# A change to a kernel

A Trainium2 kernel in Tile. Each change is traced through the code before it is run; then its result is given, and at the end why.

## The inputs

From the reference program:

~~~python
D_MODEL = 1024
BATCH = 1
SEQ = 1024
DEPTH = 1
DEC_BATCH = 1
DEC_SEQ = 1024
PAST_LEN = 128
HEAD_DIM = 64
N_HEADS_A = D_MODEL // (2 * HEAD_DIM)
N_HEADS_B = D_MODEL // (2 * HEAD_DIM)
N_KV_B = N_HEADS_B // 4
WIDTH_A = N_HEADS_A * HEAD_DIM
WIDTH_B = N_HEADS_B * HEAD_DIM
MIX_WIDTH = WIDTH_A + WIDTH_B
KV_WIDTH_B = N_KV_B * HEAD_DIM
IN_COLS = 3 * WIDTH_A + WIDTH_B + 2 * KV_WIDTH_B
IN_SPLITS = (WIDTH_A, 2 * WIDTH_A, 3 * WIDTH_A, 3 * WIDTH_A + WIDTH_B, 3 * WIDTH_A + WIDTH_B + KV_WIDTH_B)
DILATED_PATTERNS = ((128, 1), (512, 4), (2048, 16))
N_MEM = 256
N_HEADS_MEM = 4
HEAD_DIM_MEM = D_MODEL // N_HEADS_MEM
D_FF = 2816
CONV_W = 3
GRID_W = 64
ROPE_THETA = 10000.0
Q_BLOCK = 128
LN_EPS = 1e-5
RMS_EPS = 1e-6
kernel_name = 'hybrid_dilated_axial_gqa_encoder'
_first_inputs = setup_inputs
_narrow_inputs = setup_inputs
~~~

The reference program's inputs, by name, type and shape:

~~~text
x_prompt: float32 [1, 1024, 1024]
x_sample: float32 [1, 1024, 1024]
mem_prompt: float32 [1, 256, 1024]
mem_sample: float32 [1, 256, 1024]
w_in: float32 [1, 1024, 2304]
q_norm_g: float32 [1, 64]
k_norm_g: float32 [1, 64]
out_norm_a: float32 [1, 512]
out_norm_b: float32 [1, 512]
w_o: float32 [1, 1024, 1024]
ln1_g: float32 [1, 1024]
ln1_b: float32 [1, 1024]
wc_q: float32 [1, 1024, 1024]
wc_k: float32 [1, 1024, 1024]
wc_v: float32 [1, 1024, 1024]
wc_o: float32 [1, 1024, 1024]
ln2_g: float32 [1, 1024]
ln2_b: float32 [1, 1024]
w_up: float32 [1, 1024, 5632]
conv_w: float32 [1, 3, 2816]
conv_b: float32 [1, 2816]
w_down: float32 [1, 2816, 1024]
ln3_g: float32 [1, 1024]
ln3_b: float32 [1, 1024]
~~~

## The kernel

This version passes the check below. Parts that the changes do not touch are left out, as marked.

~~~python
import itertools
import math
from contextlib import ExitStack
import numpy as np
import concourse.bass as bass
import concourse.tile as tile
from concourse import mybir
F32 = mybir.dt.float32
F32R = mybir.dt.float32r
AF = mybir.ActivationFunctionType
ALU = mybir.AluOpType
X = mybir.AxisListType.X
D = 1024
T = 1024
NT = 8
NMEM = 256
DFF = 2816
NFF = DFF // 128
ALPHA = 2.0 ** 0.25
# ... lines 20 to 26 left out
def shape_constants():
    f = np.float32
    pos = np.arange(T)
# ... lines 30 to 38 left out
    ident = np.eye(128, dtype=f)
# ... lines 40 to 43 left out
    phase = phase.reshape(2, 128, 256).transpose(1, 0, 2)
    band = np.zeros((128, 3, 256), f)
    for j, (i, t0) in enumerate(((0, 0), (1, 64), (7, 768))):
        tq = 128 * i + np.arange(128)[:, None]
        m, rl = np.divmod(np.arange(256)[None, :], 64)
        r, l = np.divmod(rl, 16)
        tk = t0 + 64 * m + 4 * l + r
        band[:, j] = np.where(np.abs(tq - tk) <= 64, f(0), f(BIG))
    return {
        "tabs": np.ascontiguousarray(tabs.reshape(NT, 128, 8, 64).transpose(1, 0, 2, 3)),
        "ident": ident,
        "phase": np.ascontiguousarray(phase),
        "band": np.ascontiguousarray(band),
    }
def bcast_rows(ap, n):
    return bass.AP(tensor=ap.tensor, offset=ap.offset, ap=[[0, 128], [1, n]])
class Trunk:
    def __init__(self, ctx, tc, a, taps=None):
        self.ctx, self.tc, self.nc, self.a = ctx, tc, tc.nc, a
        self.taps = taps or {}
        nc = self.nc
        P = lambda name, bufs=1, **k: ctx.enter_context(tc.tile_pool(name=name, bufs=bufs, **k))
        self.dram = P("dram", 1, space=bass.MemoryType.DRAM)
        self.const = P("const")
        self.resid = P("resid", 2, side="right")
        self.raw = P("raw", 3, side="right")
        self.small = P("small", 4, side="right")
        self.psum = P("psum", 2, space=bass.MemoryType.PSUM)
        self.flip = 0
    def pA(self):
        return self.psum.tile([128, 1024], F32, name="pS")
    def pT(self):
        return self.psum.tile([128, 512], F32, name="pT")
    def pO(self):
        return self.psum.tile([128, 512], F32, name="pO")
    def pB(self):
        self.flip ^= 1
        return self.pT() if self.flip else self.pO()
    def copy(self, out, in_, scale=None):
        if scale is None:
            self.nc.scalar.activation(out, in_, AF.Copy)
        else:
            self.nc.scalar.activation(out, in_, AF.Copy, scale=scale)
    def split(self, hi, lo, src):
        self.copy(hi, src)
        self.dve_mark = self.nc.vector.tensor_sub(lo, src, hi.bitcast(F32))
    def wsplit(self, hi, lo, raw, act=False, dve=False):
        nc = self.nc
        if act:
            self.copy(hi, raw)
        else:
            nc.gpsimd.tensor_scalar(hi, raw, 1.0, 0.0, op0=ALU.mult, op1=ALU.add)
        return (nc.vector if dve else nc.gpsimd).tensor_sub(lo, raw, hi.bitcast(F32))
    def mm3(self, out, sh, sl, mh, ml, start, stop):
        mm = self.nc.tensor.matmul
        mm(out, sh, mh, start=start, stop=False)
        mm(out, sh, ml, start=False, stop=False)
        mm(out, sl, mh, start=False, stop=stop)
    def dma(self, out, in_, more=False):
        with ExitStack() as es:
            for i in ([self.sp_last] if self.sp_last else []) + ([self.hold.pop(0)] if self.hold and not more else []):
                es.enter_context(self.tc.issue_after(i.ins))
            self.sp_last = self.nc.sync.dma_start(out, in_)
    def rpow(self, out, ms, _=None):
        self.nc.gpsimd.tensor_tensor(out, ms, self.neghalf[:, :1].to_broadcast(list(ms.shape)), op=ALU.pow)
    def constants(self):
        nc, a, const = self.nc, self.a, self.const
        self.ident = const.tile([128, 128], F32, name="ident")
        nc.scalar.dma_start(self.ident, a["ident"])
        self.neghalf = const.tile([128, 1], F32, name="neghalf")
        nc.vector.memset(self.neghalf, -0.5)
    def conv_constants(self):
        nc, a, const = self.nc, self.a, self.const
        cw = const.tile([128, 128], F32, name="cw")
        nc.vector.memset(cw, 0.0)
        for j in range(3):
            nc.sync.dma_start(cw[j * NFF:(j + 1) * NFF], a["conv_w"][0, j].rearrange("(f c) -> f c", c=128))
        nc.sync.dma_start(cw[3 * NFF:4 * NFF], a["conv_b"][0].rearrange("(f c) -> f c", c=128))
        p = self.pB()
        nc.tensor.transpose(p[:, :128], cw, self.ident)
        self.cwt = const.tile([128, 4, NFF], F32, name="cwt")
        nc.vector.tensor_copy(self.cwt.rearrange("p j f -> p (j f)"), p[:, :4 * NFF])
    def mem_in(self, xl):
        nc, a = self.nc, self.a
        mm = [self.resid.tile([128, 2, 2, 2, 512], F32R, name="mT", tag="res") for _ in range(2)]
        self.mT = mT = [mm[i // 2][:, i % 2] for i in range(4)]
        for i in range(4):
            m = xl.tile([128, 2, 512], F32, name="xt")
            nc.sync.dma_start(m, a["memT"][:, 2 * i:2 * i + 2])
            self.split(mT[i][:, :, 0], mT[i][:, :, 1], m)
    def cross_prep(self, G, U):
        nc, a, tc = self.nc, self.a, self.tc
        with ExitStack() as es:
            P = lambda name, bufs, side="left": es.enter_context(
                tc.tile_pool(name=name, bufs=bufs, side=side, reuse_waits="tile"))
            ev = P("cev", 8)
            wp = [P(f"cwp{i}", 1) for i in range(4)]
            kp = P("ckt", 6)
# ... lines 142 to 144 left out
            def colblock(w, dt):
                r = self.raw.tile([128, 8, 128], F32, name="raw")
                nc.sync.dma_start(r, a[w][0].rearrange("(k p) c -> p k c", p=128)[:, :, dt * 128:(dt + 1) * 128])
                return r
            def proj(w, dt, scale):
                r = colblock(w, dt)
                t = next(wp).tile([128, 2, 8, 128], F32R, name="wcs")
                self.wsplit(t[:, 0], t[:, 1], r)
                p = self.pB()
                for k in range(8):
                    mk = mT[k // 2]
                    self.mm3(p, t[:, 0, k], t[:, 1, k], mk[:, k % 2, 0], mk[:, k % 2, 1], k == 0, k == 7)
                o = kp.tile([128, 2, 512], F32R, name="kvT")
                self.copy(o[:, 0], p, scale)
                nc.vector.scalar_tensor_tensor(o[:, 1], p, scale, o[:, 0].bitcast(F32),
                                               op0=ALU.mult, op1=ALU.subtract)
                return o
            for h in range(4):
                kt, wq = [], []
                for d in range(2):
                    dt = 2 * h + d
                    kt.append(proj("wc_k", dt, -0.0625))
                    r = self.raw.tile([128, D], F32, name="raw")
                    self.marks.append(nc.sync.dma_start(r, a["wc_qT"][dt * 128:(dt + 1) * 128]))
                    t = next(wp).tile([128, 2, 1024], F32R, name="wcs")
                    self.split(t[:, 0], t[:, 1], r)
                    wq.append(t)
                for k in range(8):
                    p = self.pB()
                    c = slice(k * 128, k * 128 + 128)
                    for d in range(2):
                        self.mm3(p, wq[d][:, 0, c], wq[d][:, 1, c], kt[d][:, 0], kt[d][:, 1], d == 0, d == 1)
                    o = ev.tile([128, 512], F32, name="gev", tag="cev")
                    if k % 2:
                        self.copy(o, p)
                    else:
                        nc.vector.tensor_copy(o, p)
                    cs = slice((h % 2) * 256, (h % 2) * 256 + 256)
                    for g in range(2):
                        nc.sync.dma_start(G[g][h // 2, k, :, cs], o[:, g * 256:(g + 1) * 256])
            for h in range(4):
                vt, wo = [], []
                for d in range(2):
                    dt = 2 * h + d
                    vt.append(proj("wc_v", dt, 1.0))
                    r = self.raw.tile([128, D], F32, name="raw")
                    self.marks.append(nc.sync.dma_start(r, a["wc_o"][0, dt * 128:(dt + 1) * 128]))
                    t = next(wp).tile([128, 2, 1024], F32R, name="wcs")
                    self.wsplit(t[:, 0], t[:, 1], r)
                    wo.append(t)
                for g in range(2):
                    for mt in range(2):
                        c = slice(g * 256 + mt * 128, g * 256 + mt * 128 + 128)
                        for n in range(2):
                            ns = slice(n * 512, n * 512 + 512)
                            p = self.pB()
                            for d in range(2):
                                self.mm3(p, vt[d][:, 0, c], vt[d][:, 1, c],
                                         wo[d][:, 0, ns], wo[d][:, 1, ns], d == 0, d == 1)
                            o = ev.tile([128, 512], F32, name="uev", tag="cev")
                            if n:
                                self.copy(o, p)
                            else:
                                nc.vector.tensor_copy(o, p)
                            self.last_out = nc.sync.dma_start(U[g][n, h * 2 + mt], o)
    def transpose_to(self, t8, k0, src, n):
        nc = self.nc
        p = self.pA()
        for k in range(n):
            nc.tensor.transpose(p[:, k * 128:(k + 1) * 128], src[:, k * 128:(k + 1) * 128], self.ident)
        v = p[:, :n * 128].rearrange("p (k c) -> p k c", k=n)
        self.split(t8[:, 0, k0:k0 + n], t8[:, 1, k0:k0 + n], v)
    def wload(self, src, n=512, fast=0, kps=range(4), after=None, tiles=None):
        out = []
        for kp in kps:
            r = self.raw.tile([128, 2, n], F32, name="raw")
            with self.tc.issue_after(after.ins) if after else ExitStack():
                self.w_dma = self.nc.sync.dma_start(r, src(kp))
            t = tiles[kp] if tiles else self.wts.tile([128, 2, 2, n], F32R, name="wts")
            self.wsplit(t[:, :, 0], t[:, :, 1], r, fast > 0, fast > 1 or (fast == 1 and kp % 2 == 0))
            out.append(t)
        return out
    def gemm(self, out, t8, w, ks=range(8)):
        for k in ks:
            wk = w[k // 2]
            self.mm3(out, t8[:, 0, k], t8[:, 1, k], wk[:, k % 2, 0], wk[:, k % 2, 1], k == 0, k == 7)
    def phase_in(self, g, S, tabd):
# ... lines 232 to 234 left out
        es = ExitStack()
        P = lambda name, bufs=1, side="right": es.enter_context(
            self.tc.tile_pool(name=name, bufs=bufs, side=side, reuse_waits="tile"))
        xl, tabp, wk, vs, t1p = P("xl", 2, "left"), P("tabs"), P("rope", 2), P("vs", 3), P("t1p", 4)
        xT = []
        def x_in(ct):
            xt = xl.tile([128, 8, 128], F32, name="xt")
            t8 = self.t8.tile([128, 2, 8, 128], F32R, name="t8")
            n = 2 if g == 0 and ct == 0 else 1
            for j in range(n):
                k = slice(j * 8 // n, (j + 1) * 8 // n)
                nc.sync.dma_start(xt[:, k], xd[ct, :, k])
                if g == 0 and ct in (1, 3):
                    self.wsplit(t8[:, 0, k], t8[:, 1, k], xt[:, k])
                else:
                    self.split(t8[:, 0, k], t8[:, 1, k], xt[:, k])
            xT.append(t8)
        tabs = tabp.tile([128, NT, 8, 64], F32, name="tabs")
        def load_tabs():
# ... lines 254 to 256 left out
            with self.tc.issue_after(self.w_dma.ins):
                for j in range(0, NT, 2):
                    nc.sync.dma_start(tabs[:, j:j + 2], a["tabs"][:, j:j + 2])
            for q, gn in ((0, "q_norm_g"), (1, "k_norm_g")):
# ... lines 261 to 263 left out
                nc.gpsimd.tensor_mul(c, c, gt[:, None, :].to_broadcast([128, NT, 64]))
                sv = s.rearrange("p t (a b e) -> p t a b e", a=2, b=2)
                gv = gt.rearrange("p (a b e) -> p a b e", a=2, b=2)
                for aa in range(2):
                    for b in range(2):
                        nc.gpsimd.tensor_mul(sv[:, :, aa, b], sv[:, :, aa, b],
                                             gv[:, None, aa, 1 - b].to_broadcast([128, NT, 16]))
            nc.sync.dma_start(tabd, tabs)
        def rope(p, nh, ct, tab, half):
            nb = 64 // (2 * half)
            pv = p.rearrange("p (h b s e) -> p h b s e", h=nh, b=nb, s=2)
            t1 = t1p.tile([128, 512], F32, name="t1")[:, :nh * 64]
            t2 = wk.tile([128, 512], F32, name="t2")[:, :nh * 64]
# ... lines 277 to 279 left out
            tv = t2.rearrange("p (h b s e) -> p h b s e", h=nh, b=nb, s=2)
# ... lines 281 to 287 left out
        def headnorm(p, t1, nh):
            sq = wk.tile([128, 512], F32, name="t2")[:, :nh * 64]
# ... lines 290 to 294 left out
            tv = t1.rearrange("p (h e) -> p h e", h=nh)
            nc.gpsimd.tensor_mul(tv, tv, ss[:, :, None].to_broadcast([128, nh, 64]))
        def va_out(p, ct):
            v = t1p.tile([128, 512], F32, name="t1")
# ... lines 299 to 306 left out
        def qk_out(t1, n, dst, ct, perm):
# ... lines 308 to 312 left out
            if perm:
                p = p.rearrange("p (k l r) -> p k l r", l=16, r=4)
                hi, lo = [v[:, l].rearrange("p k (m r l) -> p (k m) l r", m=2, r=4) for l in range(2)]
            else:
                p = p.rearrange("p (k c) -> p k c", k=n)
                hi, lo = v[:, 0], v[:, 1]
# ... lines 319 to 321 left out
        todo = []
        for ch in range(5):
# ... lines 324 to 329 left out
            first = []
            if ch == 0:
# ... lines 332 to 339 left out
                if g == 0:
                    first = [self.pB() for _ in range(4)]
# ... lines 342 to 345 left out
                w4 = self.resid.tile([128, 4, 2, 2, 256], F32R, name="res")
# ... lines 347 to 349 left out
            for ct in range(NT):
# ... lines 351 to 361 left out
                elif ch == 3:
                    t1 = rope(p, 8, ct, 4, 16)
                    headnorm(p, t1, 8)
                    todo.append((t1, 4, S["qb"], ct, False))
                else:
                    t1 = rope(p[:, :128], 2, ct, 6, 16)
# ... lines 368 to 380 left out
    def attention(self, g, S):
        nc, a = self.nc, self.a
        es = ExitStack()
        P = lambda name, bufs=1: es.enter_context(
            self.tc.tile_pool(name=name, bufs=bufs, reuse_waits="tile"))
# ... lines 386 to 406 left out
        gain = {}
        def gain_loads():
            for nme in ("out_norm_a", "out_norm_b"):
                gain[nme] = gn.tile([128, 512], F32, name=nme)
                self.dma(gain[nme], bcast_rows(a[nme], 512))
        o1s = self.resid.tile([128, 8, 512], F32, name="res")
        o2s = self.resid.tile([128, 8, 512], F32, name="res")
# ... lines 414 to 434 left out
        def a_loads(h):
# ... lines 436 to 444 left out
            hs = slice(h * 64, h * 64 + 128)
# ... lines 446 to 452 left out
        def a_unit(h, kind, u):
            e = {}
            def qk():
# ... lines 456 to 472 left out
                for n in range(4):
                    i = 4 * u + n
                    m = phase[:, i % 2] if kind == 0 else band[:, 0 if i == 0 else (2 if i == 7 else 1)]
                    nc.vector.tensor_tensor_reduce(out=s[:, n], in0=p[:, n * 256:(n + 1) * 256], in1=m,
                                                   scale=1.0, scalar=3.0e38, op0=ALU.add, op1=ALU.min,
# ... lines 478 to 482 left out
            def tp():
                s = e["s"]
                pt = e["pt"] = ptp.tile([128, 4, 2, 128], F32, name="pta", tag="pt")
                for half in range(2):
                    p = self.pT()
                    for c in range(4):
                        nc.tensor.transpose(p[:, c * 128:(c + 1) * 128],
                                            s[:, half * 2 + c // 2, (c % 2) * 128:(c % 2) * 128 + 128], self.ident)
                    o = pt[:, 2 * half:2 * half + 2].rearrange("p a b c -> p (a b c)")
                    if half:
                        nc.vector.tensor_copy(o, p)
                    else:
                        self.copy(o, p)
            def pv1():
                pt = e["pt"]
                po = self.pO()
                hs = slice((h % 2) * 64, (h % 2) * 64 + 64)
                for n in range(4):
                    i = 4 * u + n
                    for j in range(2):
                        if kind == 0:
                            v = hd[h]["v1"][:, 2 * (i // 2) + j, hs]
                        else:
                            v = hd[h]["v2"][:, 7 + j if i == 0 else (9 + j if i == 7 else i - 1 + j), hs]
                        nc.tensor.matmul(po[:, n * 64:(n + 1) * 64], pt[:, n, j], v, start=j == 0, stop=j == 1)
                dst = o1s if kind == 0 else o2s
                nc.vector.tensor_copy(dst[:, 4 * u:4 * u + 4, h * 64:(h + 1) * 64],
                                      po[:, :256].rearrange("p (t e) -> p t e", t=4))
            def pv2():
                pass
            return qk, tp, pv1, pv2
        cmb = {}
        def combine_head():
            o1v = S["o1"].rearrange("(l r) c -> l r c", r=4)
            s1v = S["s1"].rearrange("(l r) c -> l r c", r=4)
# ... lines 518 to 521 left out
            nc.sync.dma_start(st1n.rearrange("p t s h -> p t (s h)"), S["s1"].rearrange("(t p) c -> p t c", p=128))
# ... lines 523 to 534 left out
        def rmsnorm(o, gn):
            self.rmsnorm(o, gn, nm.tile([128, 512], F32, name="rsq"), sm.tile([128, 1], F32, name="rss"))
        def combine(ct):
            o1 = nm.tile([128, 512], F32, name="o1n")
            nc.sync.dma_start(o1, S["o1"][ct * 128:(ct + 1) * 128])
            v1_ = o1.rearrange("p (h e) -> p h e", h=8)
            v2_ = o2s[:, ct].rearrange("p (h e) -> p h e", h=8)
            with self.tc.issue_after(self.pool_mark.ins), self.tc.issue_after(self.dve_mark.ins):
                combine_rows(ct, o1, v1_, v2_)
        def combine_rows(ct, o1, v1_, v2_):
            nc.gpsimd.tensor_mul(v1_, v1_, cmb["w1"][:, ct, :, None].to_broadcast([128, 8, 64]))
            nc.vector.tensor_mul(v2_, v2_, cmb["w2"][:, ct, :, None].to_broadcast([128, 8, 64]))
            nc.gpsimd.tensor_add(o2s[:, ct], o2s[:, ct], o1)
            rmsnorm(o2s[:, ct], gain["out_norm_a"])
        bd = {}
        def b_loads(kv):
            if kv == 0:
                bd["v"] = slot(v2p).tile([128, 8, 2, 128], F32R, name="v2")
                self.dma(bd["v"].bitcast(F32), S["vb"].rearrange("(t p) h u e -> p t h (u e)", p=128))
                bd["ob"] = self.resid.tile([128, 8, 512], F32, name="res")
            bd["ks", kv] = k_load(S["kb"], kv)
        def b_q(h):
            bd["qs", h] = q_load(S["qb"], h)
        def b_unit(cp, h, cc):
            ct = 2 * cp + cc
            key = (cp, h)
            def qk():
# ... lines 562 to 564 left out
                p = self.pA()
                for n in range(2):
                    ns = slice(n * 512, n * 512 + 512)
                    for hl in range(2):
                        nc.tensor.matmul(p[:, ns], q[:, ct * 128:(ct + 1) * 128], ks[:, hl, ns],
# ... lines 570 to 573 left out
                nc.scalar.activation(s, p, AF.Exp, bias=mn, scale=-1.0, accum_out=bd["den", key][:, cc:cc + 1])
            def tp():
                s = bd.pop(("s", ct, h))
                if cc == 0:
                    bd["pt", key] = [ptp.tile([128, 8, 2, 128], F32R, name="ptb", tag="pt") for _ in range(2)]
                hi, lo = bd["pt", key]
                for half in range(2):
                    p = self.pT()
                    for c in range(4):
                        k = half * 4 + c
                        nc.tensor.transpose(p[:, c * 128:(c + 1) * 128], s[:, k * 128:(k + 1) * 128], self.ident)
                    kk = slice(half * 4, half * 4 + 4)
                    psplit(hi[:, kk, cc], lo[:, kk, cc], p, half == 1 and (cp, h) < (3, 5))
            def pv1():
                if cc == 0:
                    return
                hl = bd.pop(("pt", key))
                po = self.pO()
# ... lines 592 to 596 left out
                self.copy(ot[:64, 1], po[64:, :256])
                nc.vector.tensor_add(ot[:64, 0], po[:64, :256], ot[:64, 1])
            def pv2():
                if cc == 0:
                    return
                ot = bd.pop(("ot", key))
                rd = sm.tile([128, 2], F32, name="rd")
                nc.vector.reciprocal(rd, bd.pop(("den", key)))
                po = self.pO()
                for c in range(2):
                    nc.tensor.transpose(po[:, c * 64:(c + 1) * 64], ot[:64, 0, c * 128:(c + 1) * 128], self.ident[:64, :64])
                ob = bd["ob"]
                nc.vector.tensor_mul(ob[:, 2 * cp:2 * cp + 2, h * 64:(h + 1) * 64],
                                     po[:, :128].rearrange("p (t e) -> p t e", t=2),
                                     rd[:, :, None].to_broadcast([128, 2, 64]))
                if h == 7 and cp < 3:
                    for c in range(2):
                        rmsnorm(ob[:, 2 * cp + c], gain["out_norm_b"])
            return qk, tp, pv1, pv2
        units, hooks = [], {}
        def at(i, f, *args):
            hooks.setdefault(i, []).append((f, args))
# ... lines 619 to 628 left out
        for ct in range(NT):
# ... lines 630 to 634 left out
        for i in range(n + 4):
            for f, args in hooks.get(i, []):
                f(*args)
# ... lines 638 to 645 left out
        es.close()
        return o2s, bd["ob"]
    def rmsnorm(self, o, gn, sq, ss):
        nc = self.nc
        nc.scalar.activation(sq, o, AF.Square, accum_out=ss)
        nc.vector.tensor_scalar(ss, ss, 1.0 / 512, RMS_EPS, op0=ALU.mult, op1=ALU.add)
        self.rpow(ss, ss)
        nc.vector.scalar_tensor_tensor(o, o, ss, gn, op0=ALU.mult, op1=ALU.mult)
    def ln_load(self, i):
        nc, a = self.nc, self.a
        g = self.lnp.tile([128, D], F32, name="lng")
        b = self.lnp.tile([128, D], F32, name="lnb")
        nc.sync.dma_start(g, bcast_rows(a[f"ln{i}_g"], D))
        nc.sync.dma_start(b, bcast_rows(a[f"ln{i}_b"], D))
        return g, b
    def layernorm(self, y, gb, cut=0):
        nc = self.nc
        mv = self.small.tile([128, 2], F32, name="bmv")
        rs = self.small.tile([128, 2], F32, name="brs")
        st = self.small.tile([128, 2, 6], F32, name="bst")
        for j in range(2):
            nc.vector.bn_stats(st[:, j], y[:, j * 512:(j + 1) * 512])
        nc.vector.bn_aggr(mv, st)
        nc.vector.tensor_scalar_add(rs[:, 0:1], mv[:, 1:2], LN_EPS)
        self.rpow(rs[:, 0:1], rs[:, 0:1])
        l, r = slice(0, cut), slice(cut, D)
        if cut:
            nc.vector.scalar_tensor_tensor(y[:, l], y[:, l], mv[:, 0:1], gb[0][:, l],
                                           op0=ALU.subtract, op1=ALU.mult)
        nc.vector.tensor_scalar(rs[:, 1:2], mv[:, 0:1], rs[:, 0:1], -1.0, op0=ALU.mult, op1=ALU.mult)
        nc.scalar.activation(y[:, r], y[:, r], AF.Identity, bias=rs[:, 1:2], scale=rs[:, 0:1])
        last = nc.gpsimd.tensor_mul(y[:, r], y[:, r], gb[0][:, r])
        if cut:
            last = nc.gpsimd.tensor_add(y[:, r], y[:, r], gb[1][:, r])
            nc.vector.scalar_tensor_tensor(y[:, l], y[:, l], rs[:, 0:1], gb[1][:, l], op0=ALU.mult, op1=ALU.add)
# ... lines 681 to 692 stand in the diff
        self.dma(gain, bcast_rows(a["out_norm_b"], 512))
        gb = self.ln_load(1)
# ... lines 695 to 701 stand in the diff
            self.transpose_to(t8, 4, ob[:, ct], 4)
            mT.append(t8)
        for ct in range(2):
            m_t(ct)
# ... lines 706 to 717 stand in the diff
                p = self.pB()
                self.gemm(p, mT[ct], w)
                nc.vector.scalar_tensor_tensor(yt(ct)[:, ns], xr, ALPHA, p, op0=ALU.mult, op1=ALU.add)
# ... lines 721 to 743 stand in the diff
                f(*args)
        pT = [[], []]
        for n in range(2):
            w = self.wload(lambda kp: G[g][n, 2 * kp:2 * kp + 2].rearrange("k p c -> p k c"), fast=1)
            for ct in range(NT):
                if ct % 2 == 0:
                    pp = self.t8.tile([128, 2, 2, 4, 128], F32R, name="t8")
                    pT[n] += [pp[:, 0], pp[:, 1]]
                p = self.pB()
# ... lines 753 to 759 stand in the diff
                    nc.scalar.activation(s[:, js], p[:, js], AF.Exp, bias=mn[:, j:j + 1], scale=-1.0,
                                         accum_out=den[:, j:j + 1])
                nc.vector.reciprocal(den, den)
                sv = s.rearrange("p (h k) -> p h k", h=2)
                nc.gpsimd.tensor_mul(sv, sv, den[:, :, None].to_broadcast([128, 2, 256]))
                drain(1)
                todo.append((self.transpose_to, (pT[n][ct], 0, s, 4)))
        for n in range(2):
            ns = slice(n * 512, n * 512 + 512)
            w = self.wload(lambda kp: U[g][n, 2 * kp:2 * kp + 2].rearrange("k p c -> p k c"), fast=1)
            for ct in range(NT):
                p = self.pB()
                for k in range(8):
                    t = pT[k // 4][ct]
                    self.mm3(p, t[:, 0, k % 4], t[:, 1, k % 4], w[k // 2][:, k % 2, 0], w[k // 2][:, k % 2, 1],
                             k == 0, k == 7)
                v = yt(ct)[:, ns]
                nc.vector.scalar_tensor_tensor(v, v, ALPHA, p, op0=ALU.mult, op1=ALU.add)
# ... lines 778 to 872 stand in the diff
        self.constants()
        dt = lambda name, shape: self.dram.tile(shape, F32, name=name)
        G = [dt(f"G{g}", [2, 8, 128, 512]) for g in range(2)]
        U = [dt(f"U{g}", [2, 8, 128, 512]) for g in range(2)]
        tabd = dt("tabd", [128, NT, 8, 64])
        stages = stages or ("in", "prep", "att", "mid", "ffn")
        dumps = {"G0": G[0], "U0": U[0]}
        for g in range(2):
            S = {"qa": dt(f"qa{g}", [128, 2, 4, T]), "ka": dt(f"ka{g}", [128, 2, 4, T]),
                 "va": dt(f"va{g}", [T, 512]), "vc": dt(f"vc{g}", [T, 512]), "vb": dt(f"vb{g}", [T, 2, 2, 64]),
                 "qb": dt(f"qb{g}", [128, 2, 4, T]), "kb": dt(f"kb{g}", [128, 2, 1, T]),
                 "o1": dt(f"o1{g}", [T, 512]), "s1": dt(f"s1{g}", [T, 16])}
            dumps.update({k + str(g): v for k, v in S.items()})
            def gemm_pools(es, n8):
                P = lambda name, bufs, side="left": es.enter_context(
# ... lines 888 to 895 stand in the diff
                    self.phase_in(g, S, tabd)
            if g == 0 and "prep" in stages:
                self.cross_prep(G, U)
            if "att" in stages:
                o2s, ob = self.attention(g, S)
                if "oa" in self.taps:
# ... lines 902 to 912 stand in the diff
            if k in dumps:
                nc.sync.dma_start(v, dumps[k])
def trunk(tc, aps, taps=None, stages=None):
    with ExitStack() as ctx:
        Trunk(ctx, tc, aps, taps).run(stages)
_INS = ["x_prompt", "x_sample", "mem_prompt", "mem_sample", "w_in", "q_norm_g", "k_norm_g", "out_norm_a", "out_norm_b",
        "w_o", "ln1_g", "ln1_b", "wc_q", "wc_k", "wc_v", "wc_o", "ln2_g", "ln2_b", "w_up", "conv_w", "conv_b",
        "w_down", "ln3_g", "ln3_b"]
# ... lines 921 to 927 stand in the diff
        arrays[f"xT{g}"] = np.ascontiguousarray(arrays[n].reshape(NT, 128, 8, 128).transpose(0, 3, 2, 1))
    mem = np.concatenate([arrays["mem_prompt"][0], arrays["mem_sample"][0]], 0)
    arrays["memT"] = np.ascontiguousarray(mem.reshape(512, 8, 128).transpose(2, 1, 0))
    arrays["wc_qT"] = np.ascontiguousarray(arrays["wc_q"][0].T)
    aps = {n: nc.dram_tensor(n, v.shape, mybir.dt.from_np(v.dtype), kind="ExternalInput").ap()
           for n, v in arrays.items()}
    for i in range(2):
        aps[f"out{i}"] = nc.dram_tensor(f"out{i}", (T, D), F32, kind="ExternalOutput").ap()
    with tile.TileContext(nc, schedule_with_timeline_sim=True) as tc:
        trunk(tc, aps)
    r = _run(nc, [arrays], core_ids=[0])
    return tuple(np.asarray(r.results[0][f"out{i}"]).reshape(1, T, D) for i in range(2))
~~~

## The check

Each version is built for the chip and then run in the instruction-level simulator with its race detector on. The run must end, and the outputs must be finite and agree with the reference within bounds. A version can fail by a data race, a semaphore race, a deadlock, NaN or inf, wrong values, a read of memory that it has not written, or a refusal by the build. The simulator fills memory that was never written with NaN and refuses most reads of bytes that still belong to an earlier tile. Tile gives a tile its slot at its first write; tiles of one tag take their slots in the order in which the code first writes them, while other ready work may be reordered; a deadlock over slots is found when the kernel is built.

## Change 1, to the kernel above

~~~diff
--- before.py
+++ after.py
@@ -681,12 +681,13 @@
         else:
             nc.vector.tensor_add(y, y, gb[1])
         return last
-    def phase_mid(self, g, S, o2s, ob, G, U):
+    def phase_mid(self, g, S, o2s, ob, G, U, yD):
         nc, a = self.nc, self.a
         es = ExitStack()
         P = lambda name, bufs=1: es.enter_context(
             self.tc.tile_pool(name=name, bufs=bufs, side="right", reuse_waits="tile"))
-        wk = P("mid", 2)
+        self.lnp = P("lnp")
+        wtile = lambda: self.wk.tile([128, 512], F32, name="wk")
         x = a["x_prompt" if g == 0 else "x_sample"][0]
         w_o = a["w_o"][0].rearrange("(k p) c -> p k c", p=128)
         gain = self.raw.tile([128, 512], F32, name="raw")
@@ -695,7 +696,7 @@
         mT = []
         def m_t(ct):
             if ct >= NT - 2:
-                self.rmsnorm(ob[:, ct], gain, wk.tile([128, 512], F32, name="cs"),
+                self.rmsnorm(ob[:, ct], gain, wtile(),
                              self.small.tile([128, 1], F32, name="rss"))
             t8 = self.t8.tile([128, 2, 8, 128], F32R, name="t8")
             self.transpose_to(t8, 0, o2s[:, ct], 4)
@@ -706,12 +707,12 @@
         y = [self.resid.tile([128, 4, D], F32, name="res") for _ in range(2)]
         yt = lambda ct: y[ct // 4][:, ct % 4]
         x1T = []
-        late = []
+        after = []
         for n in range(2):
             ns = slice(n * 512, n * 512 + 512)
             w = self.wload(lambda kp: w_o[:, 2 * kp:2 * kp + 2, ns], fast=0, after=self.sp_last)
             for ct in range(NT):
-                xr = wk.tile([128, 512], F32, name="xr")
+                xr = wtile()
                 nc.sync.dma_start(xr, x[ct * 128:(ct + 1) * 128, ns])
                 if len(mT) < NT:
                     m_t(len(mT))
@@ -721,23 +722,53 @@
                 if n == 1:
                     self.layernorm(yt(ct), gb)
                     x1T.append(self.t8.tile([128, 2, 8, 128], F32R, name="t8"))
-                    late.append(ct)
-                    if len(late) > 2:
-                        c = late.pop(0)
+                    after.append(ct)
+                    if len(after) > 2:
+                        c = after.pop(0)
                         self.transpose_to(x1T[c], 0, yt(c), 8)
         gb = self.ln_load(2)
-        x2T = []
-        def x2t(x2, ct):
-            c = slice((ct % 4) * 128, (ct % 4) * 128 + 128)
-            for j in range(2):
-                p = self.pB()
-                for k in range(4):
-                    nc.tensor.transpose(p[:, k * 128:(k + 1) * 128],
-                                        yt(ct)[:, (4 * j + k) * 128:(4 * j + k + 1) * 128], self.ident)
-                for i in range(2):
-                    self.split(x2[2 * j + i][:, :, 0, c], x2[2 * j + i][:, :, 1, c],
-                               p[:, i * 256:(i + 1) * 256].rearrange("p (k c) -> p k c", k=2))
-        todo = [(self.transpose_to, (x1T[c], 0, yt(c), 8)) for c in late]
+        bt = {}
+        def btile(i):
+            bt[i] = [self.t8.tile([128, 4, 512], F32R, name="t8") for _ in range(2)]
+        def block(i, j, src):
+            c = slice(j * 128, j * 128 + 128)
+            self.split(bt[i][0][:, :, c], bt[i][1][:, :, c], src.rearrange("p (k t) -> p k t", k=4))
+        quarter = {1: (0, 0), 2: (1, 0), 3: (1, 1)}
+        rawq = lambda r, o, j: yt(2 * j + o)[:, r * 512:(r + 1) * 512]
+        def sums(j):
+            add, sub = [(nc.vector if j == 3 else nc.gpsimd).__getattribute__(o) for o in ("tensor_add", "tensor_sub")]
+            b11, b21, b12, b22 = rawq(0, 0, j), rawq(1, 0, j), rawq(0, 1, j), rawq(1, 1, j)
+            t3, t2, t1, t4 = [wtile() for _ in range(4)]
+            sub(t3, b22, b12)
+            add(t2, t3, b11)
+            sub(t1, b12, b11)
+            sub(t4, b21, t2)
+            for i, t in ((6, t2), (7, t3), (5, t1), (4, t4)):
+                block(i, j, t)
+        def late(j):
+            btile(j)
+            for b in range(j):
+                block(j, b, rawq(*quarter[j], b))
+        def x2t(ct):
+            p = self.pA()
+            for k in range(8):
+                nc.tensor.transpose(p[:, k * 128:(k + 1) * 128], yt(ct)[:, k * 128:(k + 1) * 128], self.ident)
+            self.copy(yt(ct)[:, :512], p[:, :512])
+            (nc.vector.tensor_copy if ct > 5 else self.copy)(yt(ct)[:, 512:], p[:, 512:])
+            j = ct // 2
+            if ct % 2 == 0:
+                if 0 < j < 3:
+                    late(j)
+                return
+            if j == 0:
+                for i in (6, 7, 5, 4):
+                    btile(i)
+            if j:
+                block(1, j, rawq(0, 0, j))
+            sums(j)
+            for i in range(2, j + 1):
+                block(i, j, rawq(*quarter[i], j))
+        todo = [(self.transpose_to, (x1T[c], 0, yt(c), 8)) for c in after]
         def drain(keep):
             while len(todo) > keep:
                 f, args = todo.pop(0)
@@ -753,7 +784,7 @@
                 self.gemm(p, x1T[ct], w)
                 mn = self.small.tile([128, 2], F32, name="cmn")
                 nc.vector.tensor_reduce(mn, p.rearrange("p (h k) -> p h k", h=2), axis=X, op=ALU.min)
-                s = wk.tile([128, 512], F32, name="cs")
+                s = wtile()
                 den = self.small.tile([128, 2], F32, name="cden")
                 for j in range(2):
                     js = slice(j * 256, j * 256 + 256)
@@ -778,95 +809,190 @@
                 if n == 0:
                     drain(0)
                 else:
-                    if ct % 4 == 0:
-                        x2T.append([self.t8.tile([128, 2, 2, 512], F32R, name="t8") for _ in range(4)])
-                    self.last_ln = self.layernorm(yt(ct), gb, 800 if ct == NT - 1 else 0)
+                    self.layernorm(yt(ct), gb, 800 if ct == NT - 1 else 0)
+                    nc.sync.dma_start(yD[ct], yt(ct))
                     drain(1)
-                    todo.append((x2t, (x2T[-1], ct)))
+                    todo.append((x2t, (ct,)))
+        late(3)
         es.close()
-        return y, x2T, todo
-    def phase_ffn(self, g, y, x2T, todo, out):
+        return bt, todo
+    def ffn_up(self, B, todo, hD):
         nc, a = self.nc, self.a
         es = ExitStack()
         P = lambda name, bufs=1: es.enter_context(
             self.tc.tile_pool(name=name, bufs=bufs, side="right", reuse_waits="tile"))
-        wk = P("ffn", 2)
+        dp = P("ffd", 2)
         w_up = a["w_up"][0].rearrange("(k p) c -> p k c", p=128)
-        w_down = a["w_down"][0]
+        ORDER = (6, 1, 7, 5, 2, 4, 3)
+        spare = []
+        def granule():
+            if not spare:
+                t = self.wts.tile([128, 2, 2, 4, 128], F32R, name="wts")
+                spare.extend([t[:, 0], t[:, 1]])
+            return spare.pop(0)
+        def weights(f):
+            raw = []
+            for col in (f * 128, DFF + f * 128):
+                r = self.raw.tile([128, 8, 128], F32, name="raw")
+                nc.sync.dma_start(r, w_up[:, :, col:col + 128])
+                raw.append(r)
+            a11, a12, a21, a22 = raw[0][:, :4], raw[0][:, 4:], raw[1][:, :4], raw[1][:, 4:]
+            s1, s2, s3, s4 = [self.wk.tile([128, 4, 128], F32, name="wk") for _ in range(4)]
+            nc.gpsimd.tensor_add(s1, a21, a22)
+            nc.gpsimd.tensor_sub(s2, s1, a11)
+            nc.gpsimd.tensor_sub(s3, a11, a21)
+            nc.gpsimd.tensor_sub(s4, a12, s2)
+            w = {}
+            for i, src in zip(ORDER, (s2, a11, s3, s1, a12, a22, s4)):
+                w[i] = granule()
+                self.wsplit(w[i][:, 0], w[i][:, 1], src, True, i in (6, 7, 5, 3))
+            return w
+        class Tile_:
+            pass
+        def begin(f):
+            e = Tile_()
+            e.w = ready.pop(0)
+            u = self.resid.tile([128, 4096], F32, name="res") if f < 2 else sets[f % 2]
+            if f < 2:
+                sets.append(u)
+            e.c, e.v = u[:, :T], u[:, T:2 * T]
+            e.s1, e.u2, e.u3 = [u[:, 2 * T + 512 * i:2 * T + 512 * i + 512] for i in range(3)]
+            p = self.pA()
+            e.bank = {1: p[:, :512], 6: p[:, 512:], 7: self.pT(), 5: self.pO()}
+            for i, j in ((2, 1), (4, 7), (3, 5)):
+                e.bank[i] = e.bank[j]
+            return e
+        sets = []
+        def prod(e, i, hf=None):
+            cs = slice(0, 512) if hf is None else slice(256 * hf, 256 * hf + 256)
+            w, b, p = e.w[i], B[i], e.bank[i][:, cs]
+            for k in range(4):
+                for x, l in ((0, 0), (0, 1), (1, 0)):
+                    nc.tensor.matmul(p, w[:, x, k], b[l][:, k, cs], start=i in (1, 6, 7, 5) and k + x + l == 0,
+                                     stop=k == 3 and x == 1, skip_group_check=True)
+            q = lambda t: t[:, cs].rearrange("p (j t) -> p j t", t=128)
+            js = slice(0, 4) if hf is None else slice(2 * hf, 2 * hf + 2)
+            half = lambda t, o: t.rearrange("p (j o t) -> p j o t", j=4, o=2)[:, js, o]
+            add = nc.vector.tensor_add
+            if i == 1:
+                self.copy(e.s1[:, cs], p)
+                add(e.u2[:, cs], e.s1[:, cs], e.bank[6][:, cs])
+            elif i == 7:
+                add(e.u3[:, cs], e.u2[:, cs], p)
+            elif i == 5:
+                add(half(e.v, 1), q(e.u3), q(e.bank[5]))
+            elif i == 2:
+                self.copy(half(e.c, 0), q(e.bank[2]))
+            elif i == 4:
+                add(half(e.v, 0), q(e.u2), q(e.bank[4]))
+            elif i == 3:
+                add(half(e.c, 1), q(e.u2), q(e.bank[3]))
+        def end(e, f):
+            c, v = e.c, e.v
+            d = dp.tile([128, T], F32, name="d")
+            cw = lambda j: self.cwt[:, j, f:f + 1]
+            nc.scalar.activation(d, c, AF.Identity, bias=cw(3), scale=cw(1))
+            nc.vector.scalar_tensor_tensor(d[:, 1:], c[:, :T - 1], cw(0), d[:, 1:], op0=ALU.mult, op1=ALU.add)
+            nc.vector.scalar_tensor_tensor(d[:, :T - 1], c[:, 1:], cw(2), d[:, :T - 1], op0=ALU.mult, op1=ALU.add)
+            nc.scalar.activation(d, d, AF.Gelu)
+            nc.vector.tensor_mul(d, d, v)
+            nc.sync.dma_start(hD[f], d)
+        def x2t():
+            if todo:
+                fn, args = todo.pop(0)
+                fn(*args)
+        self.hs, self.wd = [], []
+        last = None
+        ready = [weights(0)]
+        for f in range(NFF):
+            e = begin(f)
+            if f == 0:
+                for i in ORDER:
+                    prod(e, i, 0)
+                    if i in (1, 4):
+                        x2t()
+                ready.append(weights(1))
+                for i in ORDER:
+                    prod(e, i, 1)
+            else:
+                for i in ORDER:
+                    prod(e, i)
+                    if last and i == 7:
+                        end(*last)
+                    if i == 5 and f < NFF - 1:
+                        ready.append(weights(f + 1))
+                    if f == NFF - 1 and i in (7, 5, 2):
+                        self.h_in(hD)
+                        if i != 2:
+                            self.wd_in(0)
+            last = (e, f)
+        end(*last)
+        es.close()
+    def h_in(self, hD):
+        f = len(self.hs)
+        r = self.raw.tile([128, T], F32, name="raw")
+        self.nc.sync.dma_start(r, hD[f])
+        h = self.t8.tile([128, 2, T], F32R, name="t8")
+        self.split(h[:, 0], h[:, 1], r)
+        self.hs.append(h)
+    def wd_in(self, n):
+        f = 2 * len(self.wd)
+        r = self.raw.tile([128, 2, 512], F32, name="raw")
+        self.nc.sync.dma_start(r, self.a["w_down"][0][f * 128:(f + 2) * 128, n * 512:(n + 1) * 512]
+                               .rearrange("(j p) c -> p j c", p=128))
+        t = self.wts.tile([128, 2, 2, 512], F32R, name="wts")
+        self.wsplit(t[:, :, 0], t[:, :, 1], r)
+        self.wd.append(t)
+    def ffn_down(self, B, yD, hD, out):
+        nc, a = self.nc, self.a
+        es = ExitStack()
+        self.lnp = es.enter_context(self.tc.tile_pool(name="lnp", bufs=1, side="right", reuse_waits="tile"))
         gb = self.ln_load(3)
+        y = [self.resid.tile([128, 4, D], F32, name="res") for _ in range(2)]
+        for i in range(2):
+            nc.sync.dma_start(y[i], yD[4 * i:4 * i + 4].rearrange("c p d -> p c d"))
         yt = lambda ct: y[ct // 4][:, ct % 4]
-        def up_w(f, col):
-            r = self.raw.tile([128, 8, 128], F32, name="raw")
-            nc.sync.dma_start(r, w_up[:, :, col:col + 128])
-            t = self.wts.tile([128, 2, 8, 128], F32R, name="wts")
-            if f == 0:
-                self.wsplit(t[:, 0], t[:, 1], r, True, True)
+        K0 = 12
+        hs = self.hs
+        def mm(p, f, ct, w, start, stop):
+            cs = slice(ct * 128, ct * 128 + 128)
+            h, t = hs[f], w[f // 2]
+            self.mm3(p, h[:, 0, cs], h[:, 1, cs], t[:, f % 2, 0], t[:, f % 2, 1], start, stop)
+        def evac(p, ct, n, first):
+            v = yt(ct)[:, n * 512:(n + 1) * 512]
+            if first:
+                nc.vector.scalar_tensor_tensor(v, v, ALPHA, p, op0=ALU.mult, op1=ALU.add)
             else:
-                with self.tc.issue_after(self.last_ln.ins) if f == 1 else ExitStack():
-                    self.wsplit(t[:, 0], t[:, 1], r)
-            return t
-        def up(p, t, hfs):
-            for k in range(8):
-                for w, l in ((0, 0), (0, 1), (1, 0)):
-                    for hf in hfs:
-                        nc.tensor.matmul(p[:, hf * 512:(hf + 1) * 512], t[:, w, k], x2T[hf][k // 2][:, k % 2, l],
-                                         start=k == 0 and w == 0 and l == 0, stop=k == 7 and w == 1)
-        def ff_tile(f):
-            tg, tv = up_w(f, f * 128), up_w(f, DFF + f * 128)
-            pg, pv = self.pA(), self.pA()
-            if f == 0:
-                up(pg, tg, (0,))
-                up(pv, tv, (0,))
-                for fn, args in todo:
-                    fn(*args)
-                up(pg, tg, (1,))
-                up(pv, tv, (1,))
-            else:
-                up(pg, tg, (0, 1))
-            c = wk.tile([128, T], F32, name="c")
-            cw = lambda j: self.cwt[:, j, f:f + 1]
-            nc.scalar.activation(c, pg, AF.Identity, bias=cw(3), scale=cw(1))
-            nc.vector.scalar_tensor_tensor(c[:, 1:], pg[:, :T - 1], cw(0), c[:, 1:], op0=ALU.mult, op1=ALU.add)
-            nc.vector.scalar_tensor_tensor(c[:, :T - 1], pg[:, 1:], cw(2), c[:, :T - 1], op0=ALU.mult, op1=ALU.add)
-            nc.scalar.activation(c, c, AF.Gelu)
-            if f:
-                up(pv, tv, (0, 1))
-            nc.vector.tensor_mul(c, c, pv)
-            h = self.t8.tile([128, 2, T], F32R, name="t8")
-            self.split(h[:, 0], h[:, 1], c)
-            return h
-        def down_w(f):
-            r = self.raw.tile([128, D], F32, name="raw")
-            nc.sync.dma_start(r, w_down[f * 128:(f + 1) * 128])
-            t = self.wts.tile([128, 2, D], F32R, name="wts")
-            self.wsplit(t[:, 0], t[:, 1], r)
-            return t
-        def down(f0, hs):
-            ws = [down_w(f0 + j) for j in range(len(hs))]
-            e = len(hs) - 1
+                nc.vector.tensor_add(v, v, p)
+        for lo, hi, n in ((0, K0, 0), (0, K0, 1), (K0, NFF, 0)):
+            bank = []
+            for _ in range(2):
+                p = self.pA()
+                bank += [p[:, :512], p[:, 512:], self.pT(), self.pO()]
+            if (lo, n) != (0, 0):
+                self.wd = [None] * (lo // 2)
+            for f in range(lo, hi):
+                if f % 2 == 0 and f // 2 >= len(self.wd):
+                    self.wd_in(n)
+                if n == 0:
+                    while len(hs) <= f:
+                        self.h_in(hD)
+                elif len(hs) < NFF:
+                    self.h_in(hD)
+                for ct in range(NT):
+                    mm(bank[ct], f, ct, self.wd, f == lo, f == hi - 1)
             for ct in range(NT):
-                cs = slice(ct * 128, ct * 128 + 128)
-                for n in range(2):
-                    ns = slice(n * 512, n * 512 + 512)
-                    p = self.pB()
-                    for j, h in enumerate(hs):
-                        self.mm3(p, h[:, 0, cs], h[:, 1, cs], ws[j][:, 0, ns], ws[j][:, 1, ns], j == 0, j == e)
-                    v = yt(ct)[:, ns]
-                    if f0 == 0:
-                        nc.vector.scalar_tensor_tensor(v, v, ALPHA, p, op0=ALU.mult, op1=ALU.add)
-                    else:
-                        nc.vector.tensor_add(v, v, p)
-                if f0 + e == NFF - 1:
-                    self.layernorm(yt(ct), gb, 896 if ct >= NT - 2 else 0)
-                    nc.sync.dma_start(out[ct * 128:(ct + 1) * 128], yt(ct))
-        hs = []
-        for f in range(0, NFF, 2):
-            new = [ff_tile(f), ff_tile(f + 1)]
-            if f and f < NFF - 2:
-                down(f - 2, hs)
-                hs = []
-            hs += new
-        down(NFF - 4, hs)
+                evac(bank[ct], ct, n, lo == 0)
+        self.wd = [None] * (K0 // 2)
+        for f in range(K0, NFF, 2):
+            self.wd_in(1)
+        for ct in range(NT):
+            p = self.pB()
+            for f in range(K0, NFF):
+                mm(p, f, ct, self.wd, f == K0, f == NFF - 1)
+            evac(p, ct, 1, False)
+            self.layernorm(yt(ct), gb, 896 if ct >= NT - 2 else 0)
+            nc.sync.dma_start(out[ct * 128:(ct + 1) * 128], yt(ct))
         es.close()
     def run(self, stages=None):
         nc, tc, a = self.nc, self.tc, self.a
@@ -888,8 +1014,8 @@
                     tc.tile_pool(name=name, bufs=bufs, side=side, reuse_waits="tile"))
                 self.wts = P("wts", 6)
                 self.t8 = P("t8", n8)
-                if n8 == 12:
-                    self.lnp = P("lnp", 1, "right")
+                if n8 == 14:
+                    self.wk = P("wk", 4, "right")
             with ExitStack() as es:
                 gemm_pools(es, 8)
                 if "in" in stages:
@@ -902,11 +1028,13 @@
                     nc.sync.dma_start(self.taps["oa"].rearrange("(t p) c -> p t c", p=128), o2s)
                     nc.sync.dma_start(self.taps["ob"].rearrange("(t p) c -> p t c", p=128), ob)
             with ExitStack() as es:
-                gemm_pools(es, 12)
+                gemm_pools(es, 14)
                 if "mid" in stages:
-                    y, x2T, todo = self.phase_mid(g, S, o2s, ob, G, U)
+                    yD, hD = dt(f"yD{g}", [NT, 128, D]), dt(f"hD{g}", [NFF, 128, T])
+                    B, todo = self.phase_mid(g, S, o2s, ob, G, U, yD)
                 if "ffn" in stages:
-                    self.phase_ffn(g, y, x2T, todo, a["out0" if g == 0 else "out1"])
+                    self.ffn_up(B, todo, hD)
+                    self.ffn_down(B, yD, hD, a["out0" if g == 0 else "out1"])
             if stages[-1] != "ffn":
                 break
         for k, v in self.taps.items():
@@ -921,7 +1049,7 @@
 def kernel(**inputs):
     import concourse.bacc as _bacc
     from concourse.bass_utils import run_bass_kernel_spmd as _run
-    nc = _bacc.Bacc("TRN2", target_bir_lowering=False, num_devices=1)
+    nc = _bacc.Bacc("TRN2", target_bir_lowering=False, num_devices=1, dynamic_dma_scratch_size=1024)
     arrays = {n: np.ascontiguousarray(inputs[n]) for n in _INS}
     arrays.update(shape_constants())
     for g, n in enumerate(("x_prompt", "x_sample")):
~~~

### Trace

**Step 1. Hunks in order.**
- `phase_mid` gains `yD`. Pool `mid` (bufs 2, tags `cs` and `xr`) goes, `lnp` opens here, and `wtile()` takes [128,512] F32 from pool `wk`.
- `m_t`: the rmsnorm scratch moves from tag `cs` to `wtile()`.
- w_o loop: `xr` moves from tag `xr` to `wtile()`; `late` becomes `after`.
- `x2T` is replaced by seven pairs of `t8` tiles (`bt`), with `sums`, `late(j)` and an `x2t` that writes transposes back into `yt`.
- Softmax: `s` moves to `wtile()`.
- U loop: y is saved to DRAM `yD`; `late(3)` follows the loop.
- `phase_ffn` becomes `ffn_up` (seven products over four PSUM banks, output to `hD`), `h_in`, `wd_in` and `ffn_down`.
- `run`: t8 has 14 slots and `wk` 4. DMA scratch is 1024.

**Step 2. Space.** Bytes per partition in mid:
- t8: 14*8192 = 114688.
- wts: 6*8192 = 49152.
- wk: 4*2048 = 8192.
- resid: 2*16384 = 32768.
- raw: 3*4096 = 12288.
- lnp: 2*4096 = 8192.

The sum is 225280. Active memory is 229376; less 1024 of scratch it is 228352, which leaves 3072. Printed constants are `ident` 512, `cw` 512, `cwt` 352 and `neghalf` 32 padded, 1408 in all. The printed `small` tags are bmv, brs, rss, cmn and cden at 32 each plus bst at 64, times 4, giving 896. That is 2304 of 3072. Tags in the left-out lines cannot be added, but the printed ones fit. The Trainium skill's SBUF page ties the scratch to software-generated descriptors; every printed DMA is issued from sync or scalar.

**Step 3. Algebra of the new products.** After `x2t`, `rawq(r,o,j)` is feature half r of token tile 2j+o.
- t3=b22-b12, t2=t3+b11, t1=b12-b11, t4=b21-t2.
- s1=a21+a22, s2=s1-a11, s3=a11-a21, s4=a12-s2.

Product 2 accumulates on product 1's bank, so c even = a11·b11+a12·b21. Product 3 lands on product 5's bank, and u2 is added: c odd = u2+P5+P3. Product 4 lands on product 7's bank: v even = u2+P7+P4. v odd = u3+P5. All four outputs match Winograd's form. Is a bit cleared mid-group? Only products 1, 6, 7 and 5 carry `start`, each the first into its own 2 KiB bank. In f=0 the two halves of a bank are run one after the other; half 1's `start` clears bits only, and half 0 has by then finished accumulating. Values hold.

**Step 4. t8 slots in the U loop.** pT holds 8 of 14. At n=1, ct=3, four pT tiles have had their last read, so 10 are free; `btile` of 6,7,5,4 takes 8. `late(1)` at ct=4 takes the other 2. ct=5 frees 2, and `late(2)` at ct=6 takes them. ct=7 frees 2, and `late(3)` takes them. The total is 14, exactly. `late(3)` reads yt(1), yt(3) and yt(5); `drain(1)` has run x2t 0..5 by then. This closes.

**Step 5. The w_o loop and the `wk` slots.** Both resid slots enter occupied: `o2s = self.resid.tile([128, 8, 512], F32, name="res")` and `bd["ob"] = self.resid.tile(...)`, with `P("resid", 2, ...)`. The two `y` tiles have the same tag. y[0] is first written by `nc.vector.scalar_tensor_tensor(yt(ct)[:, ns], xr, ALPHA, p, ...)` at ct=0, so it needs o2s or ob released. Both are read by m_t(7): `self.transpose_to(t8, 0, o2s[:, ct], 4)` and `self.transpose_to(t8, 4, ob[:, ct], 4)`.

m_t(0) and m_t(1) run before the loop. Inside it:
- ct=0: xr0, m_t(2).
- ct=1: xr1, m_t(3).
- ct=2: xr2, m_t(4).
- ct=3: xr3, m_t(5).
- ct=4: xr4, then m_t(6).
- ct=5: xr5, then m_t(7).

xr0 is read by the blocked ct=0 instruction, so its slot stays held, and xr1..xr3 likewise. Those are all 4 slots of `wk`. xr4's DMA needs a fifth. Next in the tag is the rmsnorm scratch of m_t(6), `self.rmsnorm(ob[:, ct], gain, wtile(), ...)`, then xr5, then the scratch of m_t(7).

**Step 6. Does any other order break the circle?** Can m_t(6)'s scratch pass xr4? No: one tag's first writes keep code order, and no slot is free for it anyway. Can o2s be released without the rmsnorm? Its last read is m_t(7)'s transpose into a `pA` tile. That tile follows m_t(6)'s second `pA` tile, which is first written by transposing `ob[:, 6]`, and that waits for the rmsnorm of row 6. So o2s stays held too, and ob waits directly on the rmsnorms.

The circle is: y[0]'s first write → release of o2s/ob → m_t(7) → m_t(6)'s scratch → a `wk` slot → release of xr0 → the instruction that first writes y[0].

**Step 7. Why the removed pool matters.** Before, xr had its own tag with 2 slots and `cs` its own 2. xr0 and xr1 could sit waiting for y[0] while m_t(6) and m_t(7) took `cs` slots. Their PSUM is `pA`, apart from the `pB` banks that gemms 0..3 hold. t8 needs 8 of 12 for mT. That version had no circle; the shared tag creates it.

**Step 8. Remaining places.** In `ffn_up`, begin(0) takes y[0]'s resid slot, whose last readers are issued by `late(3)`. begin(1) needs y[1], whose x2t(6) and x2t(7) run within f=0. GpSimd's new operands (`sums`, `weights`) are all in SBUF, as its lack of PSUM access requires. `sums` and `weights` each take four wk tiles, exactly the four slots, with earlier tiles having all readers issued.

**Step 9. Weighing.** The algebra, t8 count and printed space hold. The first thing met is the slot circle at g=0, w_o loop n=0, ct=4. It depends on no timing. The forecast is a deadlock over the `wk` and `res` slots, found while the kernel is built.

Verdict before the run: it deadlocks (chance of passing: 5 in 100).

### Result

The version deadlocked.

~~~text
DeadlockException: Deadlock detected!
Tile wk_7712 (needed by I-7713, InstDMACopy from kernel.py::716) is waiting for a slot of tag 'wk' (without tag= or offset=, a tile's tag is its name) of pool 'wk' (bufs=4); all of that tag's slots are held by wk_7540, wk_7583, wk_7626, wk_7669.
Tile lng_8280 (needed by I-8282, InstDMACopy from kernel.py::658) is waiting for a slot of tag 'lng' (without tag= or offset=, a tile's tag is its name) of pool 'lnp' (bufs=1); all of that tag's slots are held by lng_7484.
Tile lnb_8281 (needed by I-8283, InstDMACopy from kernel.py::659) is waiting for a slot of tag 'lnb' (without tag= or offset=, a tile's tag is its name) of pool 'lnp' (bufs=1); all of that tag's slots are held by lnb_7485.
Tile res_7518 (needed by I-7582, InstTensorScalarPtr from kernel.py::721) is waiting for a slot of tag 'res' (without tag= or offset=, a tile's tag is its name) of pool 'resid' (bufs=2); all of that tag's slots are held by res_3356, res_4449.
Tile wts_7878 (needed by I-7879, InstTensorScalarPtr from kernel.py::95) is waiting for a slot of tag 'wts' (without tag= or offset=, a tile's tag is its name) of pool 'wts' (bufs=6); all of that tag's slots are held by wts_7522, wts_7527, wts_7532, wts_7537, wts_7868, wts_7873.
Tile raw_8284 (needed by I-8285, InstDMACopy from kernel.py::222) is waiting for a slot of tag 'raw' (without tag= or offset=, a tile's tag is its name) of pool 'raw' (bufs=3); all of that tag's slots are held by raw_7482, raw_7876, raw_7881.
Tile pO_7735 (needed by I-7736, InstMatmult from kernel.py::99) is waiting for a slot of tag 'pO' (without tag= or offset=, a tile's tag is its name) of pool 'psum' (bufs=2); all of that tag's slots are held by pO_7557, pO_7643.
Tile pT_7784 (needed by I-7785, InstMatmult from kernel.py::99) is waiting for a slot of tag 'pT' (without tag= or offset=, a tile's tag is its name) of pool 'psum' (bufs=2); all of that tag's slots are held by pT_7600, pT_7686.
[cut]
~~~

## Trying a fix

Steps 5 and 6 found this: wk_7712 is xr4, wk_7540 to wk_7669 are xr0 to xr3, and res_7518 is y[0], blocked by o2s and ob. The scratch must leave tag `wk`; `raw` has room, since earlier `raw` tiles drain independently of y[0].

~~~diff
--- before.py
+++ after.py
@@ -697,5 +697,5 @@
         def m_t(ct):
             if ct >= NT - 2:
-                self.rmsnorm(ob[:, ct], gain, wtile(),
+                self.rmsnorm(ob[:, ct], gain, self.raw.tile([128, 512], F32, name="raw"),
                              self.small.tile([128, 1], F32, name="rss"))
             t8 = self.t8.tile([128, 2, 8, 128], F32R, name="t8")
~~~

`gain` keeps one of three `raw` slots; the four w_o loads pass through the other two into free `wts` slots. Both scratches then precede the n=1 loads in tag order, so m_t(7) can finish and release `o2s` and `ob`. No bytes are added, since a `raw` slot already holds 4096. The counts for `t8`, `wts` and PSUM in the new feed-forward code close, yet a race or value fault there may have been hidden. Chance of passing: 76 in 100.

The patched version passed the check.

The run confirms that taking the rmsnorm scratch out of tag `wk` ends the deadlock, and that no fault behind it fails the check; the patched version was not run on a chip. The patch cures the fault. It gives up some freedom for weight loads: the n=1 loads now queue behind both scratches in tag `raw`. The scratch need not leave tag `wk`, as the try said it must: if m_t(6) and m_t(7) were called before the w_o loop, both scratches would come ahead of xr0 in that tag. That order is untested.

## Why change 1 failed

The deciding rules stand under "The check": a tile gets its slot at its first write, and tiles of one tag are first written in code order. A scratch that a release depends on must therefore not queue behind enough tiles waiting for that release to hold every slot of the tag. Separate tags for `xr` and `cs` in pool `mid` protected these lines before the change.

On a chip. The build stops while the instructions are being ordered, so no program exists and nothing reaches a chip.

The trace in hindsight. Steps 5 and 6 decided it, and the message bears out their holders of `wk` and `res`. Recounted, m_t(6) falls at ct=4 and m_t(7) at ct=5, the space sum is 225280, and t8 reaches 14. Step 2 could not add tags in left-out lines. The patched version keeps the pools, the product algebra of step 3 and the t8 count of step 4 unchanged and passes, which supports them. The trace named no second fault, and none showed.

To carry over. When two tags are merged into one pool tag, list its first writes in code order. Check whether tiles waiting on a blocked instruction can fill every slot ahead of the scratch tile needed to unblock that instruction.
